# A change to a kernel

A Trainium2 kernel in raw Bass. Each change is traced through the code before it is run; then its result is given, and at the end why.

## The inputs

From the reference program:

~~~python
D_MODEL = 1024
BATCH = 1
SEQ = 1024
DEPTH = 1
D_MIX = D_MODEL
ROPE_THETA = 500000.0
Q_BLOCK = 128
NSA_HEADS = 8
NSA_KV_GROUPS = 2
NSA_HPG = NSA_HEADS // NSA_KV_GROUPS
NSA_HEAD_DIM = 64
NSA_ROPE_DIM = NSA_HEAD_DIM // 4
CMP_BLOCK = 32
CMP_STRIDE = 16
CMP_HIDDEN = 4 * NSA_HEAD_DIM
SLC_BLOCK = 64
SLC_TOPK = 16
WINDOW = 512
FORCE_SCORE = 1e9
MLA_HEADS = 8
MLA_NOPE_DIM = 64
MLA_ROPE_DIM = 32
MLA_V_DIM = 64
MLA_Q_RANK = 384
MLA_KV_RANK = 256
D_FF = 2816
ALPHA = (2.0 * DEPTH) ** 0.25
BETA = (8.0 * DEPTH) ** -0.25
N_MOD = 9
EPS = 1e-5
NSA_Q = NSA_HEADS * NSA_HEAD_DIM
NSA_KV = NSA_KV_GROUPS * NSA_HEAD_DIM
NSA_GATE = 3 * NSA_HEADS
IN_SIZES = [NSA_Q] + [NSA_KV] * 6 + [NSA_GATE, MLA_Q_RANK, MLA_KV_RANK, MLA_ROPE_DIM]
D_IN = sum(IN_SIZES)
kernel_name = "hymba_nsa_mla_macaron_deepnorm_adaln"
_drawn_inputs = setup_inputs
def setup_inputs(seed: int = 0) -> dict:
    key = jax.random.key(seed)
    ks = jax.random.split(key, 24)
    n = lambda k, shape, s: jax.random.normal(k, shape, jnp.float32) * s
    L = DEPTH
    return {
        "x": n(ks[0], (BATCH, SEQ, D_MODEL), 1.0),
        "c": n(ks[1], (BATCH, D_MODEL), 1.0),
        "w_ada": n(ks[2], (L, D_MODEL, N_MOD * D_MODEL), 0.25 * D_MODEL ** -0.5),
        "b_ada": n(ks[3], (L, N_MOD * D_MODEL), 0.01),
        "ln_g": 1.0 + n(ks[4], (L, 3, D_MODEL), 0.02),
        "ln_b": n(ks[5], (L, 3, D_MODEL), 0.02),
        "ffn1_wg": n(ks[6], (L, D_MODEL, D_FF), D_MODEL ** -0.5),
        "ffn1_wu": n(ks[7], (L, D_MODEL, D_FF), D_MODEL ** -0.5),
        "ffn1_wd": n(ks[8], (L, D_FF, D_MODEL), BETA * D_FF ** -0.5),
        "w_in": n(ks[9], (L, D_MODEL, D_IN), D_MODEL ** -0.5),
        "cmp_k_pos": n(ks[10], (L, CMP_BLOCK, NSA_HEAD_DIM), 0.02),
        "cmp_k_w1": n(ks[11], (L, CMP_BLOCK * NSA_HEAD_DIM, CMP_HIDDEN), (CMP_BLOCK * NSA_HEAD_DIM) ** -0.5),
        "cmp_k_w2": n(ks[12], (L, CMP_HIDDEN, NSA_HEAD_DIM), CMP_HIDDEN ** -0.5),
        "cmp_v_pos": n(ks[13], (L, CMP_BLOCK, NSA_HEAD_DIM), 0.02),
        "cmp_v_w1": n(ks[14], (L, CMP_BLOCK * NSA_HEAD_DIM, CMP_HIDDEN), (CMP_BLOCK * NSA_HEAD_DIM) ** -0.5),
        "cmp_v_w2": n(ks[15], (L, CMP_HIDDEN, NSA_HEAD_DIM), CMP_HIDDEN ** -0.5),
        "mla_q_norm": 1.0 + n(ks[16], (L, MLA_Q_RANK), 0.02),
        "mla_kv_norm": 1.0 + n(ks[17], (L, MLA_KV_RANK), 0.02),
        "mla_w_uq": n(ks[18], (L, MLA_Q_RANK, MLA_HEADS * (MLA_NOPE_DIM + MLA_ROPE_DIM)), MLA_Q_RANK ** -0.5),
        "mla_w_ukv": n(ks[19], (L, MLA_KV_RANK, MLA_HEADS * (MLA_NOPE_DIM + MLA_V_DIM)), MLA_KV_RANK ** -0.5),
        "w_out": n(ks[20], (L, D_MIX, D_MODEL), BETA * D_MIX ** -0.5),
        "ffn2_wg": n(ks[21], (L, D_MODEL, D_FF), D_MODEL ** -0.5),
        "ffn2_wu": n(ks[22], (L, D_MODEL, D_FF), D_MODEL ** -0.5),
        "ffn2_wd": n(ks[23], (L, D_FF, D_MODEL), BETA * D_FF ** -0.5),
    }
def setup_inputs(seed=0):
    import zlib
    import numpy as np
    out = dict(_drawn_inputs(seed))
    spreads = {}
    factors = {'b_ada': 7.767,
     'cmp_k_pos': 50.813,
     'cmp_k_w1': 3.713,
     'cmp_k_w2': 3.694,
     'cmp_v_pos': 64.0,
     'mla_q_norm': 8.0,
     'mla_kv_norm': 8.0}
    for name, (base, spread) in spreads.items():
        noise = np.random.default_rng([zlib.crc32(name.encode()), seed]).standard_normal(out[name].shape)
        drawn = base * np.exp(spread * noise) if base else spread * noise
        out[name] = __import__('jax').numpy.asarray(drawn.astype(out[name].dtype))
    for name, factor in factors.items():
        out[name] = (out[name] * factor).astype(out[name].dtype)
    return out
~~~

## The kernel

This version passes the check below. Parts that the changes do not touch are left out, as marked.

~~~python
from contextlib import ExitStack
import concourse.bass as bass
from concourse import mybir
F32 = mybir.dt.float32
F32R = mybir.dt.float32r
ALU = mybir.AluOpType
ACT = mybir.ActivationFunctionType
AX = mybir.AxisListType.X
P = 128
HALF = 512
T = 1024
D = 1024
TT = T // P
DC = D // P
D_FF = 2816
FC = D_FF // P
N_MOD = 9
ALPHA = 2.0 ** 0.25
EPS = 1e-5
HD = 64
HEADS = 8
GROUPS = 2
# ... lines 23 to 41 left out
CMP_PAD = 64
CMP_STRIDE = 16
CMP_BLOCK = 32
CMP_PAIRS = CMP_BLOCK // 2
CMP_HIDDEN = 4 * HD
WINDOW_BLOCKS = 4
MASKED = -1e30
NO_KEY = -1e20
class Scope:
    finished = []
    def __init__(self, nc, stage, side="left"):
        self.nc, self.stage, self.side, self.stack, self.sems = nc, stage, side, ExitStack(), []
# ... lines 54 to 59 left out
    def sb(self, name, shape, dt=F32):
        return self.stack.enter_context(self.nc.sbuf_tensor(f"{self.stage}_{name}", shape, dt, side=self.side))
    def ps(self, name, shape):
        return self.stack.enter_context(self.nc.psum_tensor(f"{self.stage}_{name}", shape, F32))
    def sem(self, name):
        self.sems.append(self.nc.alloc_semaphore(f"{self.stage}_{name}"))
        return self.sems[-1]
    def block(self):
        return self.stack.enter_context(self.nc.Block())
def constants(nc, ident, ones):
    with Scope(nc, "const") as s:
        filled = s.sem("filled")
        block = s.block()
        @block.gpsimd
        def _(pool):
            pool.memset(ones[:, :], 1.0)
            pool.memset(ident[:, :], 0.0).then_inc(filled, 1)
# ... lines 77 to 79 left out
def modulation(nc, c, w_ada, b_ada, x, ones, x_sb, shift, scale, gate_dram):
    with Scope(nc, "mod") as s:
# ... lines 82 to 86 left out
        part = s.sb("part", [P, N_MOD, D])
        cols = s.ps("cols", [P, 6, DC])
# ... lines 89 to 92 left out
        block = s.block()
        w_src = w_ada[0].rearrange("(p k) n -> p k n", k=DC)
        @block.sync
        def _(sp):
            sp.dma_start(c_col[:, :], c.rearrange("b (p k) -> (b p) k", k=DC)).then_inc(c_in, 16)
            sp.wait_ge(zeroed, 1)
            sp.dma_start(part[0:1, :, :], b_ada.rearrange("l (v n) -> l v n", n=D)).then_inc(b_in, 16)
# ... lines 100 to 113 left out
        def _(pool):
            pool.memset(part[:, :, :], 0.0).then_inc(zeroed, 1)
        @block.scalar
        def _(act):
# ... lines 118 to 124 left out
            for n in range(3):
                f = half_one[n]
                act.activation(gate[0:1, n, :], rows[0:1, 2 * n:2 * n + 2, :].rearrange("p a b -> p (a b)"),
                               ACT.Copy, scale=f, bias=f).then_inc(gate_made, 1)
        @block.vector
        def _(dve):
            dve.wait_ge(silu_done, 1)
            dve.wait_ge(b_in, 16)
            def weigh(v):
                for k in range(DC):
# ... lines 135 to 138 left out
                    dve.scalar_tensor_tensor(out=acc, in0=w[:, k, :], scalar=silu_c[:, k:k + 1], in1=acc,
                                             op0=ALU.mult, op1=ALU.add).then_inc(w_used, 1)
# ... lines 141 to 155 left out
def modulated_transpose(nc, stage, x_sb, shift, scale, ident, u_hi, u_lo, spill=None):
    with Scope(nc, stage) as s:
        u = s.sb("u", [P, 2, HALF])
        tp = s.ps("tp", [P, 4, HALF])
        turned, placed, hi_done, lo_done = s.sem("turned"), s.sem("placed"), s.sem("hi_done"), s.sem("lo_done")
        block = s.block()
# ... lines 162 to 170 left out
        def _(pe):
            for n, (c, h) in enumerate(units):
# ... lines 173 to 176 left out
                t.then_inc(turned, 1)
        @block.scalar
        def _(act):
            for n, (c, h) in enumerate(units):
                act.wait_ge(turned, n + 1)
# ... lines 182 to 185 left out
                else:
                    made = act.activation(u[:, n % 2, :], tp[:, n % 4, :], ACT.Identity, scale=scale[:, c:c + 1],
                                          bias=shift[:, c:c + 1])
# ... lines 189 to 193 left out
        def _(dve):
            for n, (c, h) in enumerate(units):
                dve.wait_ge(placed, n + 1)
                hi = u_hi[:, c, h * HALF:(h + 1) * HALF]
                dve.tensor_copy(hi, u[:, n % 2, :]).then_inc(hi_done, 1)
                dve.wait_ge(hi_done, n + 1)
                dve.tensor_tensor(u_lo[:, c, h * HALF:(h + 1) * HALF], u[:, n % 2, :], hi.bitcast(F32),
                                  ALU.subtract).then_inc(lo_done, 1)
def swiglu(nc, stage, wg, wu, wd, gate_dram, x_sb, u_hi, u_lo):
    with Scope(nc, stage) as s:
# ... lines 204 to 213 left out
        g_ps = s.ps("g_ps", [P, T])
        u_ps = s.ps("u_ps", [P, T])
        y_ps = s.ps("y_ps", [P, 2, D])
# ... lines 217 to 222 left out
        block = s.block()
# ... lines 224 to 226 left out
        def steps(eng, one, tail=None):
# ... lines 228 to 239 left out
        def _(sp):
# ... lines 241 to 250 left out
            steps(sp, load)
        @block.scalar
        def _(act):
            def hi_of(k, f, source, done):
                if after_first(f):
                    act.wait_ge(done, f * (TT if k == "d" else 1))
                act.activation(flat(hi[k]), source, ACT.Copy).then_inc(hi_ready[k], 1)
            def hidden(f, parity):
# ... lines 259 to 261 left out
                act.activation(h_hi[:, parity, :], h_f32[:, :], ACT.Copy).then_inc(h_hi_ready, 1)
            def step(f, parity):
# ... lines 264 to 276 left out
            steps(act, step)
            hidden(FC - 1, (FC - 1) % 2)
        @block.vector
        def _(dve):
            def lo_of(k, f, source):
                dve.wait_ge(hi_ready[k], f + 1)
                dve.tensor_tensor(flat(lo[k]), source, flat(hi[k]).bitcast(F32), ALU.subtract).then_inc(split[k], 1)
            def hidden(f, parity):
# ... lines 285 to 295 left out
                dve.tensor_tensor(h_lo[:, parity, :], h_f32[:, :], h_hi[:, parity, :].bitcast(F32),
                                  ALU.subtract).then_inc(h_split, 1)
            def add_down(f):
                for i in range(TT):
                    dve.wait_ge(y_done, f * TT + i + 1)
                    dve.tensor_tensor(x_sb[:, i, :], x_sb[:, i, :], y_ps[:, i % 2, :], ALU.add).then_inc(y_added, 1)
            def step(f, parity):
# ... lines 303 to 311 left out
            steps(dve, step)
# ... lines 313 to 315 left out
        def _(pe):
            def project(k, out, f, done):
                pe.wait_ge(split[k], f + 1)
                for c in range(DC):
                    for n, (w, u) in enumerate(((hi[k], u_hi), (hi[k], u_lo), (lo[k], u_hi))):
                        for h in range(2):
                            last = pe.matmul(out[:, h * HALF:(h + 1) * HALF], w[:, c, :], u[:, c, h * HALF:(h + 1) * HALF],
                                             start=(c == 0 and n == 0), stop=(c == DC - 1 and n == 2))
                last.then_inc(done, 1)
            def down(f, parity):
                pe.wait_ge(split["d"], f + 1)
                pe.wait_ge(h_split, f + 1)
                for i in range(TT):
                    if not (isinstance(f, int) and f == 0 and i < 2):
                        pe.wait_ge(y_added, f * TT + i - 1)
                    for n, (h, w) in enumerate(((h_hi, hi["d"]), (h_hi, lo["d"]), (h_lo, hi["d"]))):
                        for e in range(2):
                            last = pe.matmul(y_ps[:, i % 2, e * HALF:(e + 1) * HALF], h[:, parity, i * P:(i + 1) * P],
                                             flat(w)[:, e * HALF:(e + 1) * HALF], start=(n == 0), stop=(n == 2))
                    last.then_inc(y_done, 1)
            def step(f, parity):
# ... lines 337 to 344 left out
            steps(pe, step)
            down(FC - 1, (FC - 1) % 2)
def layer_norm(nc, stage, x_sb, g_dram, b_dram, out_dram=None):
    with Scope(nc, stage) as s:
# ... lines 349 to 356 left out
        step, scaled, shifted, stored = s.sem("step"), s.sem("scaled"), s.sem("shifted"), s.sem("stored")
        normed = s.sem("normed")
        block = s.block()
# ... lines 360 to 369 left out
        def _(dve):
            dve.memset(eps[:, :], EPS).then_inc(eps_set, 1)
            for i in range(TT):
                for h in range(2):
                    dve.bn_stats(stats[:, i, h, :], x_sb[:, i, h * HALF:(h + 1) * HALF]).then_inc(step, 1)
            for i in range(TT):
                dve.wait_ge(step, 2 * (i + 1))
                dve.bn_aggr(mv[:, i, :], stats[:, i, :, :].rearrange("p h s -> p (h s)")).then_inc(measured, 1)
            dve.wait_ge(rooted, 1)
            dve.reciprocal(rstd[:, :], std[:, :]).then_inc(step, 1)
            dve.wait_ge(step, 2 * TT + 1)
            for i in range(TT):
                dve.tensor_scalar(x_sb[:, i, :], x_sb[:, i, :], mv[:, i, 0:1], rstd[:, i:i + 1], ALU.subtract,
# ... lines 383 to 388 left out
                dve.tensor_tensor(x_sb[:, i, :], x_sb[:, i, :], b_row[:, :], ALU.add).then_inc(shifted, 1)
        @block.scalar
        def _(act):
            act.wait_ge(measured, TT)
            act.wait_ge(eps_set, 1)
            act.activation(std[:, :], mv[:, :, 1], ACT.Sqrt, bias=eps[:, 0:1]).then_inc(rooted, 1)
def project(nc, stage, w_dram, width, blocks, u_hi, u_lo, out, gate_dram=None):
    slots = 4
    with Scope(nc, stage) as s:
# ... lines 398 to 400 left out
        if gate_dram is not None:
            gate = s.sb("gate", [P, blocks * width])
        acc = s.ps("acc", [P, TT, HALF])
# ... lines 404 to 406 left out
        block = s.block()
# ... lines 408 to 415 left out
        def steps(eng, one):
            one(0)
            with eng.Fori(1, blocks - 1) as n:
                one(n)
            one(blocks - 1)
        if blocks == 2:
            def steps(eng, one):
# ... lines 423 to 425 left out
        def per_block(split_chunk, take):
            def one(n):
                for c in range(slots, DC):
                    split_chunk(n, c)
                more = not isinstance(n, int) or n < blocks - 1
# ... lines 431 to 438 left out
        def _(sp):
            if gate_dram is not None:
                sp.dma_start(gate[:, :], gate_dram.to_broadcast([P, blocks * width])).then_inc(gate_in, 16)
# ... lines 442 to 447 left out
            steps(sp, load)
        @block.scalar
        def _(act):
            def make_hi(n, c):
# ... lines 452 to 458 left out
                act.activation(hi[:, k, :], raw[:, k, :], ACT.Copy).then_inc(hi_ready, 1)
            def take(n):
                if gate_dram is None:
                    for i in range(TT):
                        act.wait_ge(row_done, n * TT + i + 1)
                        act.activation(out[:, i, bass.ds(n * width, width)], acc[:, i, 0:width],
                                       ACT.Copy).then_inc(taken, 1)
            for c in range(slots):
                make_hi(0, c)
            steps(act, per_block(make_hi, take))
        @block.vector
        def _(dve):
            def make_lo(n, c):
# ... lines 472 to 477 left out
                dve.tensor_tensor(lo[:, k, :], raw[:, k, :], hi[:, k, :].bitcast(F32), ALU.subtract).then_inc(split, 1)
            def take(n):
                if gate_dram is not None:
                    for i in range(TT):
                        dve.wait_ge(row_done, n * TT + i + 1)
                        at = out[:, i, bass.ds(n * width, width)]
                        dve.tensor_tensor(at, at, acc[:, i, 0:width], ALU.add).then_inc(taken, 1)
# ... lines 485 to 488 left out
            steps(dve, per_block(make_lo, take))
        @block.tensor
        def _(pe):
            def one(n):
                for c in range(DC):
                    pe.wait_ge(split, n * DC + c + 1)
                    for i in range(TT):
                        if c == 0 and later(n, 0):
                            pe.wait_ge(taken, (n - 1) * TT + i + 1)
                        for m, (u, w) in enumerate(((u_hi, hi), (u_hi, lo), (u_lo, hi))):
# ... lines 499 to 504 left out
            steps(pe, one)
def rope_rows(dve, at, heads, half, cos, sin, tmp, ticks):
    sem, n = ticks
# ... lines 508 to 517 left out
    dve.tensor_tensor(x1, a, b, ALU.subtract).then_inc(sem, 1)
    dve.tensor_tensor(x2, c, d, ALU.add).then_inc(sem, 1)
# ... lines 520 to 524 left out
        block = s.block()
# ... lines 526 to 538 left out
def sparse_keys(nc, stage, h, ident, k_hi, k_lo, v, x2):
    with Scope(nc, stage) as s:
        tp = s.ps("tp", [P, 4, HALF])
        turned, hi_done, lo_done, moved = s.sem("turned"), s.sem("hi_done"), s.sem("lo_done"), s.sem("moved")
        v_hi_done = s.sem("v_hi_done")
        block = s.block()
        keys = [(br, half) for br in range(2) for half in range(2)]
# ... lines 546 to 548 left out
        def _(pe):
            for n, (kind, half) in enumerate(keys + tokens):
                col = col_k[kind] if n < len(keys) else col_c[kind]
                if n >= 4:
                    pe.wait_ge(lo_done, 4 * (n - 3))
                for i in range(4):
                    t = pe.transpose(tp[:, n % 4, i * P:(i + 1) * P], h[:, 4 * half + i, col:col + P], ident[:, :])
                t.then_inc(turned, 1)
        @block.scalar
        def _(act):
            for n, (br, half) in enumerate(keys):
                act.wait_ge(turned, n + 1)
                for g in range(GROUPS):
                    for place in range(2):
                        act.activation(k_hi[place * HD:(place + 1) * HD, br, g, half * HALF:(half + 1) * HALF],
                                       tp[g * HD:(g + 1) * HD, n % 4, :], ACT.Copy).then_inc(hi_done, 1)
            for br in range(2):
                for g in range(GROUPS):
                    rows = h[:, :, col_v[br] + g * HD:col_v[br] + (g + 1) * HD]
                    act.activation(v[:, br, g, :, 0:HD], rows, ACT.Copy).then_inc(v_hi_done, 1)
            for n, (kv, half) in enumerate(tokens):
                act.wait_ge(turned, len(keys) + n + 1)
                for g in range(GROUPS):
                    for odd in range(2):
                        act.activation(x2[odd * HD:(odd + 1) * HD, kv, g, half * 256:(half + 1) * 256],
                                       tp[g * HD:(g + 1) * HD, n % 4, odd::2], ACT.Copy).then_inc(moved, 1)
        @block.vector
        def _(dve):
            for n, (br, half) in enumerate(keys):
                for g in range(GROUPS):
                    dve.wait_ge(hi_done, 4 * n + 2 * g + 2)
                    for place in range(2):
                        cols = slice(half * HALF, (half + 1) * HALF)
                        same = k_hi[g * HD:(g + 1) * HD, br, g, cols]
                        dve.tensor_tensor(k_lo[place * HD:(place + 1) * HD, br, g, cols], tp[g * HD:(g + 1) * HD, n % 4, :],
                                          same.bitcast(F32), ALU.subtract).then_inc(lo_done, 1)
            for n, (br, g) in enumerate((br, g) for br in range(2) for g in range(GROUPS)):
                dve.wait_ge(v_hi_done, n + 1)
                rows = h[:, :, col_v[br] + g * HD:col_v[br] + (g + 1) * HD]
                dve.tensor_tensor(v[:, br, g, :, HD:2 * HD], rows, v[:, br, g, :, 0:HD].bitcast(F32), ALU.subtract)
def compress(nc, stage, x2, pos, w1, w2, k_hi, k_lo, v):
    with Scope(nc, stage) as s:
        blocks = s.sb("blocks", [P, 2, CMP_PAIRS, GROUPS, CMP_PAD])
# ... lines 592 to 595 left out
        hid_ps = s.ps("hid_ps", [P, 2, 2, HALF])
        out_ps = s.ps("out_ps", [P, 3, HALF])
        w_in, w2_in, pos_in, padded = s.sem("w_in"), s.sem("w2_in"), s.sem("pos_in"), s.sem("padded")
        placed, hid_done, gelu_done, out_done = s.sem("placed"), s.sem("hid_done"), s.sem("gelu_done"), s.sem("out_done")
        hi_done = s.sem("hi_done")
        block = s.block()
# ... lines 602 to 612 left out
        def _(pool):
            pool.memset(blocks[:, :, :, :, N_CMP:CMP_PAD], 0.0).then_inc(padded, 1)
        @block.vector
        def _(dve):
            dve.wait_ge(pos_in, 32)
            for kv in range(2):
                for a in range(CMP_PAIRS):
                    tokens = x2[:, kv, :, a:a + 8 * (N_CMP - 1) + 1:8]
                    dve.tensor_scalar(blocks[:, kv, a, :, 0:N_CMP], tokens, pos_sb[:, kv, a:a + 1], None,
                                      ALU.add).then_inc(placed, 1)
            dve.wait_ge(hi_done, 1)
            keys = out_ps[:, 0, 0:GROUPS * CMP_PAD].rearrange("p (g n) -> p g n", g=GROUPS)
            dve.tensor_tensor(k_lo[:, :, :], keys, k_hi[:, :, :].bitcast(F32), ALU.subtract)
            for g in range(GROUPS):
                dve.wait_ge(hi_done, 2 + g)
                dve.tensor_tensor(v[0:CMP_PAD, g, HD:2 * HD], out_ps[0:CMP_PAD, 1 + g, 0:HD],
                                  v[0:CMP_PAD, g, 0:HD].bitcast(F32), ALU.subtract)
        @block.tensor
        def _(pe):
            pe.wait_ge(padded, 1)
            for kv in range(2):
                pe.wait_ge(w_in, 32)
                for m in range(2):
                    for a in range(CMP_PAIRS):
                        pe.wait_ge(placed, kv * CMP_PAIRS + a + 1)
                        last = pe.matmul(hid_ps[:, kv, m, 0:GROUPS * CMP_PAD], w1_sb[:, kv, a, m * P:(m + 1) * P],
                                         blocks[:, kv, a, :, :].rearrange("p g n -> p (g n)"),
# ... lines 640 to 643 left out
            for m in range(2):
                last = pe.matmul(out_ps[:, 0, 0:GROUPS * CMP_PAD], w2_sb[:, 0, m, :], hidden[:, 0, m, :],
# ... lines 646 to 648 left out
            for g in range(GROUPS):
                for m in range(2):
                    last = pe.matmul(out_ps[0:CMP_PAD, 1 + g, 0:HD], hidden[:, 1, m, g * CMP_PAD:(g + 1) * CMP_PAD],
# ... lines 652 to 654 left out
        def _(act):
# ... lines 656 to 661 left out
            keys = out_ps[:, 0, 0:GROUPS * CMP_PAD].rearrange("p (g n) -> p g n", g=GROUPS)
            act.activation(k_hi[:, :, :], keys, ACT.Copy).then_inc(hi_done, 1)
            for g in range(GROUPS):
                act.wait_ge(out_done, 2 + g)
                act.activation(v[0:CMP_PAD, g, 0:HD], out_ps[0:CMP_PAD, 1 + g, 0:HD], ACT.Copy).then_inc(hi_done, 1)
def masks(nc, stage, ident, ident_r, causal, window, compressed):
    with Scope(nc, stage) as s:
# ... lines 669 to 671 left out
        block = s.block()
# ... lines 673 to 684 left out
        def _(dve):
            dve.tensor_copy(ident_r[:, :], ident[:, :])
# ... lines 687 to 690 left out
def latents(nc, stage, h, ident, q_norm, kv_norm, q_hi, q_lo, kv_hi, kv_lo):
    with Scope(nc, stage) as s:
        g_col = s.sb("g_col", [P, 5])
        square = s.sb("square", [P, Q_RANK])
        sums = s.sb("sums", [P, 2, TT])
# ... lines 696 to 698 left out
        u = s.sb("u", [P, 2, HALF])
        tp = s.ps("tp", [P, 4, HALF])
        g_in, eps_set, summed, rooted, inverted = (s.sem(x) for x in ("g_in", "eps_set", "summed", "rooted", "inverted"))
        scaled, turned, placed, hi_done, lo_done = (s.sem(x) for x in ("scaled", "turned", "placed", "hi_done", "lo_done"))
        block = s.block()
# ... lines 704 to 711 left out
        def _(act):
            count = 0
            for n, (col, rank) in enumerate(sides):
                for i in range(TT):
                    if count:
                        act.wait_ge(summed, count)
                    act.activation(square[:, 0:rank], h[:, i, col:col + rank], ACT.Square,
                                   accum_out=sums[:, n, i:i + 1]).then_inc(summed, 1)
# ... lines 720 to 722 left out
            for n, (col, rank) in enumerate(sides):
                act.activation(root[:, n, :], sums[:, n, :], ACT.Sqrt, scale=1.0 / rank, bias=eps[:, 0:1]).then_inc(rooted, 1)
            act.wait_ge(g_in, 32)
            for m, (n, c, half) in enumerate(units):
                act.wait_ge(turned, m + 1)
                if m >= 2:
                    act.wait_ge(lo_done, m - 1)
                act.activation(u[:, m % 2, :], tp[:, m % 4, :], ACT.Copy, scale=g_col[:, 3 * n + c:3 * n + c + 1]).then_inc(placed, 1)
        @block.vector
        def _(dve):
# ... lines 733 to 736 left out
            for n, (col, rank) in enumerate(sides):
# ... lines 738 to 740 left out
            for m, (n, c, half) in enumerate(units):
                cols = slice(half * HALF, (half + 1) * HALF)
                hi, lo = ((q_hi, q_lo), (kv_hi, kv_lo))[n]
                dve.wait_ge(placed, m + 1)
                dve.tensor_copy(hi[:, c, cols], u[:, m % 2, :]).then_inc(hi_done, 1)
                dve.wait_ge(hi_done, m + 1)
                dve.tensor_tensor(lo[:, c, cols], u[:, m % 2, :], hi[:, c, cols].bitcast(F32), ALU.subtract).then_inc(lo_done, 1)
        @block.tensor
        def _(pe):
            pe.wait_ge(scaled, 2 * TT)
            for m, (n, c, half) in enumerate(units):
# ... lines 752 to 754 left out
                for i in range(4):
                    t = pe.transpose(tp[:, m % 4, i * P:(i + 1) * P], h[:, 4 * half + i, col:col + P], ident[:, :])
                t.then_inc(turned, 1)
def latent_up(nc, stage, h, w_uq, w_ukv, q_hi, q_lo, kv_hi, kv_lo, ukv_hi, ukv_lo, v):
    with Scope(nc, stage) as s:
# ... lines 760 to 764 left out
        q_ps = s.ps("q_ps", [P, 4, HALF])
        v_ps = s.ps("v_ps", [P, 4, HALF])
        landed, hi_ready, split = s.sem("landed"), s.sem("hi_ready"), s.sem("split")
        v_done, v_hi_done, v_lo_done, q_done, q_taken = (s.sem(x) for x in ("v_done", "v_hi_done", "v_lo_done", "q_done", "q_taken"))
        block = s.block()
        parts = [(ukv_raw, ukv_hi, ukv_lo, 2), (uq_raw, uq_hi, uq_lo, 3)]
# ... lines 771 to 776 left out
        def _(act):
            for m, (raw, hi, lo, chunks) in enumerate(parts):
                act.wait_ge(landed, 16 * (m + 1))
                for c in range(chunks):
                    act.activation(hi[:, c, :], raw[:, c, :], ACT.Copy).then_inc(hi_ready, 1)
            for i in range(TT):
                act.wait_ge(v_done, i + 1)
                act.activation(v[:, :, i, 0:HD], v_ps[:, i % 4, :].rearrange("p (h d) -> p h d", d=HD), ACT.Copy).then_inc(v_hi_done, 1)
            for n in range(2 * TT):
# ... lines 786 to 788 left out
                act.activation(at, q_ps[:, n % 4, 0:half_q], ACT.Copy, scale=MLA_SCALE).then_inc(q_taken, 1)
        @block.vector
        def _(dve):
            n = 0
            for raw, hi, lo, chunks in parts:
                for c in range(chunks):
                    n += 1
                    dve.wait_ge(hi_ready, n)
                    dve.tensor_tensor(lo[:, c, :], raw[:, c, :], hi[:, c, :].bitcast(F32), ALU.subtract).then_inc(split, 1)
            for i in range(TT):
                dve.wait_ge(v_hi_done, i + 1)
                dve.tensor_tensor(v[:, :, i, HD:2 * HD], v_ps[:, i % 4, :].rearrange("p (h d) -> p h d", d=HD),
                                  v[:, :, i, 0:HD].bitcast(F32), ALU.subtract).then_inc(v_lo_done, 1)
        @block.tensor
        def _(pe):
            pe.wait_ge(split, 2)
            for i in range(TT):
# ... lines 806 to 808 left out
                for c in range(2):
                    for m, (a, w) in enumerate(((kv_hi, ukv_hi), (kv_hi, ukv_lo), (kv_lo, ukv_hi))):
# ... lines 811 to 814 left out
            for n in range(2 * TT):
# ... lines 816 to 818 left out
                for c in range(3):
                    for m, (a, w) in enumerate(((q_hi, uq_hi), (q_hi, uq_lo), (q_lo, uq_hi))):
                        last = pe.matmul(q_ps[:, n % 4, 0:half_q], a[:, c, i * P:(i + 1) * P],
                                         w[:, c, e * half_q:(e + 1) * half_q], start=(c == 0 and m == 0), stop=(c == 2 and m == 2))
                last.then_inc(q_done, 1)
def rope_latent(nc, stage, h, table):
    with Scope(nc, stage) as s:
        half = ROPE_M // 2
        tmp = s.sb("tmp", [P, 4, HEADS * half])
        ticks = s.sem("ticks")
        block = s.block()
        @block.vector
        def _(dve):
            count = (ticks, 0)
            for i in range(TT):
# ... lines 834 to 839 stand in the diff
        self.keys = keys
        self.first_row = first_row
        self.key_of = key_of
        self.widths = widths
        self.mask_of = mask_of
        self.value_of = value_of
        self.out = out
        self.adds = adds
        self.gate = gate
        self.before = before
def attend(nc, stage, units, staging, ident, ident_r):
# ... lines 851 to 879 stand in the diff
        factor_g = s.sb("factor_g", [P, 4])
# ... lines 881 to 909 stand in the diff
                    for c0 in range(0, w, HALF):
                        c1 = min(c0 + HALF, w)
                        products = u.key_of(k, c0, c1 - c0)
                        for m, (q, key) in enumerate(products):
                            last = pe.matmul(scores[:, row % 2, c0:c1], q, key, start=(m == 0), stop=(m == len(products) - 1))
                            if m == 0:
                                for at, mask in u.mask_of(k):
                                    if c0 <= at < c1:
                                        pe.matmul(scores[:, row % 2, at:at + u.keys], ident_r[:, :], mask, start=False, stop=False)
                    last.then_inc(scored, 1)
                elif kind == "turn":
# ... lines 921 to 967 stand in the diff
        @block.vector
        def _(dve):
            guards = 0
# ... lines 971 to 979 stand in the diff
                    at = neg_max[:, n % 2, k:k + 1]
                    top = dve.reduce_max(at, scores[:, row % 2, 0:u.widths[k]], AX, negate=True)
                    if u.keys == CMP_PAD:
                        top.then_inc(guarded, 1)
                        guards += 1
                        dve.wait_ge(guarded, guards)
                        top = dve.tensor_scalar(at, at, -NO_KEY, None, ALU.min)
                    top.then_inc(maxed, 1)
# ... lines 988 to 1005 stand in the diff
                        dve.tensor_tensor(factor_g[:, :], factor[:, :], u.gate, ALU.mult).then_inc(tail, 1)
                        dve.wait_ge(tail, 3 * n + 3)
# ... lines 1008 to 1014 stand in the diff
                        guards += 1
                        dve.wait_ge(guarded, guards)
                        dve.tensor_tensor(u.out, u.out, weighted[:, :, :], ALU.add).then_inc(fin, 1)
                    else:
                        dve.tensor_tensor(u.out, joined[:, :, :], wide, ALU.mult).then_inc(fin, 1)
def sparse_attention(nc, stage, h, k_hi, k_lo, v, kc_hi, kc_lo, vc, gates, ident, ident_r, causal, window, compressed):
    with Scope(nc, stage) as s:
        q = s.sb("q", [P, 2, HPG, P], F32R)
        class Staging:
            def places(self, t, side):
                for odd in range(2):
                    own, other = slice(odd * HD, (odd + 1) * HD), slice((1 - odd) * HD, (2 - odd) * HD)
                    rows = side[own, 0:2 * P].rearrange("p (a n) -> p a n", a=2)
                    yield rows, q[own, t % 2, odd::2, :], q[other, t % 2, odd::2, :]
            def pe(self, pe, t, side):
                g, i = divmod(t, TT)
                for pair in range(2):
                    col = COL_Q + (g * HPG + 2 * pair) * HD
                    last = pe.transpose(side[:, pair * P:(pair + 1) * P], h[:, i, col:col + P], ident[:, :])
                return last
            def act(self, act, t, side):
                for rows, hi, lo in self.places(t, side):
                    last = act.activation(hi, rows, ACT.Copy, scale=NSA_SCALE)
                return last
            def dve(self, dve, t, side):
                for rows, hi, lo in self.places(t, side):
# ... lines 1041 to 1049 stand in the diff
            gate = gates[:, i, g * HPG * 3 + (1, 2, 0)[branch]:(g + 1) * HPG * 3:3]
            at = (g * TT + i) % 2
            if branch == 2:
                blocks, keys, base = [0], CMP_PAD, 0
                kh, kl = kc_hi[:, g, :], kc_lo[:, g, :]
                mask = [(0, compressed[:, i, :])]
                value = lambda j: vc[0:CMP_PAD, g, :]
            else:
                blocks = list(range(max(0, i - WINDOW_BLOCKS) if branch == 1 else 0, i + 1))
                keys, base = P, blocks[0] * P
                kh, kl = k_hi[:, branch, g, :], k_lo[:, branch, g, :]
                mask = [((len(blocks) - 1) * P, causal[:, :])]
                if branch == 1 and i >= WINDOW_BLOCKS:
                    mask.append((0, window[:, :]))
                value = lambda j: v[:, branch, g, j, :]
            def key_of(r, c0, w):
                return [(q[:, at, r, :], k[:, base + c0:base + c0 + w]) for k in (kh, kl)]
            return Unit(blocks, keys, lambda j: 0, key_of, [len(blocks) * keys] * 4, lambda r: mask, value, out,
                        branch > 0, gate, [g * TT + i] if branch == 0 else [])
        units = [unit(g, i, b) for g in range(GROUPS) for i in range(TT) for b in range(3)]
        attend(nc, stage + "a", units, Staging(), ident, ident_r)
def latent_attention(nc, stage, h, kv_hi, kv_lo, ukv_hi, ukv_lo, v, ident, ident_r, causal):
    with Scope(nc, stage) as s:
        k_hi = s.sb("k_hi", [P, 2, T], F32R)
        k_lo = s.sb("k_lo", [P, 2, T], F32R)
        q_hi = s.sb("q_hi", [P, 2, HALF], F32R)
        q_lo = s.sb("q_lo", [P, 2, HALF], F32R)
        class Staging:
            def pe(self, pe, what, side):
                if what[0] == "k":
                    _, head, half = what
                    for c in range(2):
                        for m, (w, a) in enumerate(((ukv_hi, kv_hi), (ukv_hi, kv_lo), (ukv_lo, kv_hi))):
                            last = pe.matmul(side[:, :], w[:, c, head * P:(head + 1) * P], a[:, c, half * HALF:(half + 1) * HALF],
                                             start=(c == 0 and m == 0), stop=(c == 1 and m == 2))
                    return last
                for r in range(4):
                    if what[0] == "q":
                        _, head, half = what
                        rows = h[:, 4 * half + r, COL_QM + head * MD:COL_QM + (head + 1) * MD]
                    else:
                        rows = h[:, 4 * what[1] + r, COL_KR - HD:COL_KR + ROPE_M]
                    last = pe.transpose(side[0:MD, r * P:(r + 1) * P], rows, ident[:, :])
                return last
            def places(self, what, side):
                if what[0] == "q":
                    _, head, half = what
                    return [(side[0:MD, :], q_hi[0:MD, half, :], q_lo[0:MD, half, :])]
                cols = slice(what[-1] * HALF, (what[-1] + 1) * HALF)
                if what[0] == "k":
                    b = what[1] % 2
                    return [(side[0:HD, :], k_hi[0:HD, b, cols], k_lo[0:HD, b, cols])]
                return [(side[HD:MD, :], k_hi[HD:MD, b, cols], k_lo[HD:MD, b, cols]) for b in range(2)]
            def act(self, act, what, side):
                for rows, hi, lo in self.places(what, side):
                    last = act.activation(hi, rows, ACT.Copy)
                return last
            def dve(self, dve, what, side):
# ... lines 1108 to 1116 stand in the diff
            col = COL_QM + head * HD
            out = h[:, 4 * half:4 * half + 4, col:col + HD]
            def key_of(r, c0, w):
                rows = slice(r * P, (r + 1) * P)
                hi, lo = q_hi[0:MD, half, rows], q_lo[0:MD, half, rows]
                return [(hi, k_hi[0:MD, b, c0:c0 + w]), (hi, k_lo[0:MD, b, c0:c0 + w]), (lo, k_hi[0:MD, b, c0:c0 + w])]
            before = [("k", head, half), ("q", head, half)]
            if head == 0:
                before = [("r", half)] + before
            widths = [(4 * half + r + 1) * P for r in range(4)]
            return Unit(blocks, P, lambda j: max(0, j - 4 * half), key_of, widths,
                        lambda r: [((4 * half + r) * P, causal[:, :])], lambda j: v[:, head, j, :], out, False, None, before)
        units = [unit(head, half) for head in range(HEADS) for half in range(2)]
        attend(nc, stage + "a", units, Staging(), ident, ident_r)
# ... lines 1131 to 1133 left out
        block = s.block()
# ... lines 1135 to 1141 left out
        block = s.block()
# ... lines 1143 to 1147 left out
        block = s.block()
# ... lines 1149 to 1155 left out
def layer(nc, x, c, w_ada, b_ada, ln_g, ln_b, ffn1_wg, ffn1_wu, ffn1_wd, w_in, cmp_k_pos, cmp_k_w1, cmp_k_w2,
# ... lines 1157 to 1159 left out
    gate_dram = nc.dram_tensor("gate_rows", [3, D], F32, kind="Internal").ap()
    x_dram = nc.dram_tensor("x_rows", [T, D], F32, kind="Internal").ap()
    norm_rows = lambda n: (ln_g[0, n:n + 1, :], ln_b[0, n:n + 1, :])
    with Scope(nc, "all") as a:
        ident = a.sb("ident", [P, P])
# ... lines 1165 to 1174 left out
        constants(nc, ident, ones)
        masks(nc, "masks", ident, ident_r, causal, window, compressed)
        load_rows(nc, "tables", [(table[:, :, :], rope_table)])
        with ExitStack() as h_alive:
            with Scope(nc, "mix_in", side="right") as r:
# ... lines 1180 to 1183 left out
                modulated_transpose(nc, "turn1", x_sb, shift[:, 0, :], scale[:, 0, :], ident, u_hi, u_lo)
                swiglu(nc, "ffn1", ffn1_wg, ffn1_wu, ffn1_wd, gate_dram[0:1, :], x_sb, u_hi, u_lo)
                layer_norm(nc, "norm1", x_sb, *norm_rows(0))
                modulated_transpose(nc, "turn2", x_sb, shift[:, 1, :], scale[:, 1, :], ident, u_hi, u_lo, (x_dram, x_out))
# ... lines 1188 to 1193 left out
            with Scope(nc, "sparse") as b:
# ... lines 1195 to 1200 left out
                with Scope(nc, "compress") as t:
                    x2 = t.sb("x2", [P, 2, GROUPS, HALF])
                    sparse_keys(nc, "keys", h, ident, k_hi, k_lo, v, x2)
                    compress(nc, "cmp", x2, (cmp_k_pos, cmp_v_pos), (cmp_k_w1, cmp_v_w1), (cmp_k_w2, cmp_v_w2),
                             kc_hi, kc_lo, vc)
                sparse_attention(nc, "nsa", h, k_hi, k_lo, v, kc_hi, kc_lo, vc, gates, ident, ident_r, causal, window,
                                 compressed)
            with Scope(nc, "latent") as b:
# ... lines 1209 to 1213 left out
                with Scope(nc, "queries") as t:
                    q_hi = t.sb("q_hi", [P, 3, T], F32R)
                    q_lo = t.sb("q_lo", [P, 3, T], F32R)
                    latents(nc, "rms", h, ident, mla_q_norm, mla_kv_norm, q_hi, q_lo, kv_hi, kv_lo)
                    latent_up(nc, "up", h, mla_w_uq, mla_w_ukv, q_hi, q_lo, kv_hi, kv_lo, ukv_hi, ukv_lo, v)
                rope_latent(nc, "rope2", h, table)
                latent_attention(nc, "mla", h, kv_hi, kv_lo, ukv_hi, ukv_lo, v, ident, ident_r, causal)
# ... lines 1221 to 1227 left out
            modulated_transpose(nc, "turn3", h, None, None, ident, u_hi, u_lo)
        project(nc, "out", w_out[0], HALF, 2, u_hi, u_lo, x_sb, gate_dram[1:2, :])
        layer_norm(nc, "norm2", x_sb, *norm_rows(1))
        modulated_transpose(nc, "turn4", x_sb, shift[:, 2, :], scale[:, 2, :], ident, u_hi, u_lo)
# ... lines 1232 to 1237 left out
def rope_rows_table():
    import numpy as np
    parts = []
    for width in (ROPE_N, ROPE_M):
# ... lines 1242 to 1244 left out
        parts += [np.cos(angle), np.sin(angle)]
    return np.concatenate(parts, axis=1).astype(np.float32)
def kernel(**inputs):
# ... lines 1248 to 1253 left out
    args = [nc.dram_tensor(name, a.shape, mybir.dt.from_np(a.dtype), kind="ExternalInput").ap() for name, a in arrays.items()]
    out = nc.dram_tensor("out_x", (1, T, D), F32, kind="ExternalOutput").ap()
# ... lines 1256 to 1258 left out
~~~

## The check

Each version is built for the chip and then run in the instruction-level simulator with its race detector on. The run must end, and the outputs must be finite and agree with the reference within bounds. A version can fail by a data race, a semaphore race, a deadlock, NaN or inf, wrong values, a read of memory that it has not written, or a refusal by the build. The simulator fills memory that was never written with NaN and refuses most reads of bytes that still belong to an earlier tile.

## Change 1, to the kernel above

~~~diff
--- before.py
+++ after.py
@@ -834,6 +834,8 @@
                 cos, sin = table[:, i, ROPE_N:ROPE_N + half], table[:, i, ROPE_N + half:ROPE_N + 2 * half]
                 at = h[:, i, COL_QM:COL_QM + HEADS * MD].rearrange("p (h d) -> p h d", d=MD)[:, :, HD:MD]
                 count = rope_rows(dve, at, HEADS, half, cos, sin, tmp, count)
+RING = 3
+LAG = 2
 class Unit:
     def __init__(self, blocks, keys, first_row, key_of, widths, mask_of, value_of, out, adds, gate, before):
         self.blocks = blocks
@@ -851,29 +853,35 @@
     steps = []
     def ahead(n):
         return [("stage", n, x) for x in units[n].before] + [("score", n, r) for r in range(4)]
+    turned = []
+    def applied_block(which):
+        n, k = which
+        if k == 0 and n:
+            steps.append(("finish", n - 1, 0))
+        steps.append(("apply", n, k))
     steps += ahead(0)
     for n, u in enumerate(units):
         later = ahead(n + 1) if n + 1 < len(units) else []
         for k in range(len(u.blocks)):
             steps.append(("turn", n, k))
-            if k == 0 and n:
-                steps.append(("finish", n - 1, 0))
             share = -(-len(later) // (len(u.blocks) - k))
             steps += later[:share]
             later = later[share:]
-            if k:
-                steps.append(("apply", n, k - 1))
-        steps.append(("apply", n, len(u.blocks) - 1))
+            turned.append((n, k))
+            if len(turned) > LAG:
+                applied_block(turned.pop(0))
+    for block in turned:
+        applied_block(block)
     steps.append(("finish", len(units) - 1, 0))
+    ring_no = {x: m for m, x in enumerate(x for x in steps if x[0] in ("turn", "stage", "finish"))}
+    hi_no = {x: m for m, x in enumerate(x for x in steps if x[0] in ("turn", "stage"))}
     turn_no = {x: m for m, x in enumerate(x for x in steps if x[0] == "turn")}
-    side_no = {x: m for m, x in enumerate(x for x in steps if x[0] in ("stage", "finish"))}
-    stage_no = {x: m for m, x in enumerate(x for x in steps if x[0] == "stage")}
     with Scope(nc, stage) as s:
         exps = s.sb("exps", [P, 2, 4, T])
-        sums = s.sb("sums", [P, 2, 4])
+        sums = s.sb("sums", [P, 4, 4])
         neg_max = s.sb("neg_max", [P, 2, 4])
-        turned_hi = s.sb("turned_hi", [P, 2, HALF], F32R)
-        turned_lo = s.sb("turned_lo", [P, 2, HALF], F32R)
+        turned_hi = s.sb("turned_hi", [P, RING, HALF], F32R)
+        turned_lo = s.sb("turned_lo", [P, RING, HALF], F32R)
         out_sb = s.sb("out_sb", [P, 4, P])
         floor = s.sb("floor", [P, 4])
         factor = s.sb("factor", [P, 4])
@@ -881,29 +889,27 @@
         joined = s.sb("joined", [P, 4, HD])
         weighted = s.sb("weighted", [P, 4, HD])
         scores = s.ps("scores", [P, 2, T])
-        turn_ps = s.ps("turn_ps", [P, 2, HALF])
+        ring = s.ps("ring", [P, RING, HALF])
         out_ps = s.ps("out_ps", [P, HALF])
-        side_ps = s.ps("side_ps", [P, HALF])
         scored, maxed, exped, guarded = s.sem("scored"), s.sem("maxed"), s.sem("exped"), s.sem("guarded")
-        turn_done, turn_hi, turn_split = s.sem("turn_done"), s.sem("turn_hi"), s.sem("turn_split")
+        ring_full, hi_done, ring_free = s.sem("ring_full"), s.sem("hi_done"), s.sem("ring_free")
         applied, out_moved = s.sem("applied"), s.sem("out_moved")
-        side_done, side_hi, side_free = s.sem("side_done"), s.sem("side_hi"), s.sem("side_free")
         tail, fin = s.sem("tail"), s.sem("fin")
         block = s.block()
+        bank_of = lambda step: ring[:, ring_no[step] % RING, :] if step in ring_no else None
         @block.tensor
         def _(pe):
             for step in steps:
                 kind, n, k = step
                 u = units[n]
-                if kind in ("stage", "finish"):
-                    m = side_no[step]
-                    if m:
-                        pe.wait_ge(side_free, m)
+                bank = bank_of(step)
+                if step in ring_no and ring_no[step] >= RING:
+                    pe.wait_ge(ring_free, ring_no[step] - RING + 1)
                 if kind == "stage":
-                    staging.pe(pe, k, side_ps).then_inc(side_done, 1)
+                    staging.pe(pe, k, bank).then_inc(ring_full, 1)
                 elif kind == "score":
                     row = 4 * n + k
-                    pe.wait_ge(side_free, staging.needed(step, steps, side_no))
+                    pe.wait_ge(ring_free, ring_no[[x for x in steps if x[0] == "stage" and x[1] <= n][-1]] + 1)
                     if row >= 2:
                         pe.wait_ge(exped, row - 1)
                     w = u.widths[k]
@@ -921,47 +927,46 @@
                     j = turn_no[step]
                     first = u.first_row(u.blocks[k])
                     pe.wait_ge(exped, 4 * n + 4)
-                    if j >= 2:
-                        pe.wait_ge(turn_split, j - 1)
                     for r in range(first, 4):
-                        last = pe.transpose(turn_ps[0:u.keys, j % 2, r * P:(r + 1) * P],
+                        last = pe.transpose(bank[0:u.keys, r * P:(r + 1) * P],
                                             exps[:, n % 2, r, k * u.keys:(k + 1) * u.keys], ident[:, :])
-                    last.then_inc(turn_done, 1)
+                    last.then_inc(ring_full, 1)
                 elif kind == "apply":
                     j = turn_no[("turn", n, k)]
                     cols = slice(u.first_row(u.blocks[k]) * P, HALF)
-                    pe.wait_ge(turn_split, j + 1)
+                    pe.wait_ge(ring_free, ring_no[("turn", n, k)] + 1)
                     if k == 0 and n:
                         pe.wait_ge(out_moved, n)
                     for m, part in enumerate((turned_hi, turned_lo)):
-                        last = pe.matmul(out_ps[:, cols], u.value_of(u.blocks[k]), part[0:u.keys, j % 2, cols],
+                        last = pe.matmul(out_ps[:, cols], u.value_of(u.blocks[k]), part[0:u.keys, j % RING, cols],
                                          start=(k == 0 and m == 0), stop=(k == len(u.blocks) - 1 and m == 1))
                     last.then_inc(applied, 1)
                 else:
                     pe.wait_ge(out_moved, n + 1)
                     for r in range(4):
-                        last = pe.transpose(side_ps[:, r * P:(r + 1) * P], out_sb[:, r, :], ident[:, :])
-                    last.then_inc(side_done, 1)
+                        last = pe.transpose(bank[:, r * P:(r + 1) * P], out_sb[:, r, :], ident[:, :])
+                    last.then_inc(ring_full, 1)
         @block.scalar
         def _(act):
             for step in steps:
                 kind, n, k = step
                 u = units[n]
+                bank = bank_of(step)
                 if kind == "stage":
-                    act.wait_ge(side_done, side_no[step] + 1)
-                    staging.act(act, k, side_ps).then_inc(side_hi, 1)
+                    act.wait_ge(ring_full, ring_no[step] + 1)
+                    staging.act(act, k, bank).then_inc(hi_done, 1)
                 elif kind == "score":
                     row = 4 * n + k
                     act.wait_ge(maxed, row + 1)
                     act.activation(exps[:, n % 2, k, 0:u.widths[k]], scores[:, row % 2, 0:u.widths[k]], ACT.Exp,
-                                   bias=neg_max[:, n % 2, k:k + 1], accum_out=sums[:, n % 2, k:k + 1]).then_inc(exped, 1)
+                                   bias=neg_max[:, n % 2, k:k + 1], accum_out=sums[:, n % 4, k:k + 1]).then_inc(exped, 1)
                 elif kind == "turn":
                     j = turn_no[step]
                     cols = slice(u.first_row(u.blocks[k]) * P, HALF)
-                    act.wait_ge(turn_done, j + 1)
-                    if j >= 2:
-                        act.wait_ge(applied, j - 1)
-                    act.activation(turned_hi[0:u.keys, j % 2, cols], turn_ps[0:u.keys, j % 2, cols], ACT.Copy).then_inc(turn_hi, 1)
+                    act.wait_ge(ring_full, ring_no[step] + 1)
+                    if j >= RING:
+                        act.wait_ge(applied, j - RING + 1)
+                    act.activation(turned_hi[0:u.keys, j % RING, cols], bank[0:u.keys, cols], ACT.Copy).then_inc(hi_done, 1)
                 elif kind == "apply" and k == len(u.blocks) - 1:
                     act.wait_ge(applied, turn_no[("turn", n, k)] + 1)
                     act.activation(out_sb[:, :, :].rearrange("p r c -> p (r c)"), out_ps[:, :], ACT.Copy).then_inc(out_moved, 1)
@@ -971,9 +976,10 @@
             for step in steps:
                 kind, n, k = step
                 u = units[n]
+                bank = bank_of(step)
                 if kind == "stage":
-                    dve.wait_ge(side_hi, stage_no[step] + 1)
-                    staging.dve(dve, k, side_ps).then_inc(side_free, 1)
+                    dve.wait_ge(hi_done, hi_no[step] + 1)
+                    staging.dve(dve, k, bank).then_inc(ring_free, 1)
                 elif kind == "score":
                     row = 4 * n + k
                     dve.wait_ge(scored, row + 1)
@@ -988,18 +994,18 @@
                 elif kind == "turn":
                     j = turn_no[step]
                     cols = slice(u.first_row(u.blocks[k]) * P, HALF)
-                    dve.wait_ge(turn_hi, j + 1)
-                    dve.tensor_tensor(turned_lo[0:u.keys, j % 2, cols], turn_ps[0:u.keys, j % 2, cols],
-                                      turned_hi[0:u.keys, j % 2, cols].bitcast(F32), ALU.subtract).then_inc(turn_split, 1)
+                    dve.wait_ge(hi_done, hi_no[step] + 1)
+                    dve.tensor_tensor(turned_lo[0:u.keys, j % RING, cols], bank[0:u.keys, cols],
+                                      turned_hi[0:u.keys, j % RING, cols].bitcast(F32), ALU.subtract).then_inc(ring_free, 1)
                 elif kind == "finish":
                     if n:
                         dve.wait_ge(fin, n)
-                    dve.tensor_scalar(floor[:, :], sums[:, n % 2, :], 1e-30, None, ALU.max).then_inc(tail, 1)
+                    dve.tensor_scalar(floor[:, :], sums[:, n % 4, :], 1e-30, None, ALU.max).then_inc(tail, 1)
                     dve.wait_ge(tail, 3 * n + 1)
                     dve.reciprocal(factor[:, :], floor[:, :]).then_inc(tail, 1)
-                    dve.wait_ge(side_done, side_no[step] + 1)
-                    parts = side_ps[:, :].rearrange("p (r a d) -> p r d a", a=2, d=HD)
-                    dve.tensor_reduce(joined[:, :, :], parts, AX, ALU.add).then_inc(side_free, 1)
+                    dve.wait_ge(ring_full, ring_no[step] + 1)
+                    parts = bank[:, :].rearrange("p (r a d) -> p r d a", a=2, d=HD)
+                    dve.tensor_reduce(joined[:, :, :], parts, AX, ALU.add).then_inc(ring_free, 1)
                     dve.wait_ge(tail, 3 * n + 2)
                     by = factor
                     if u.gate is not None:
@@ -1008,7 +1014,7 @@
                         by = factor_g
                     else:
                         dve.sem_inc(tail, 1)
-                    dve.wait_ge(side_free, side_no[step] + 1)
+                    dve.wait_ge(ring_free, ring_no[step] + 1)
                     wide = by[:, :].unsqueeze(2).to_broadcast([P, 4, HD])
                     if u.adds:
                         dve.tensor_tensor(weighted[:, :, :], joined[:, :, :], wide, ALU.mult).then_inc(guarded, 1)
@@ -1041,9 +1047,6 @@
                     last = dve.scalar_tensor_tensor(out=lo, in0=rows, scalar=NSA_SCALE, in1=hi.bitcast(F32),
                                                     op0=ALU.mult, op1=ALU.subtract)
                 return last
-            def needed(self, step, steps, side_no):
-                tiles = [x for x in steps if x[0] == "stage" and x[1] <= step[1]]
-                return side_no[tiles[-1]] + 1
         def unit(g, i, branch):
             col = COL_Q + g * HPG * HD
             out = h[:, i, col:col + HPG * HD].rearrange("p (r d) -> p r d", d=HD)
@@ -1108,9 +1111,6 @@
                 for rows, hi, lo in self.places(what, side):
                     last = dve.tensor_tensor(lo, rows, hi.bitcast(F32), ALU.subtract)
                 return last
-            def needed(self, step, steps, side_no):
-                own = [x for x in steps if x[0] == "stage" and x[1] <= step[1]]
-                return side_no[own[-1]] + 1
         def unit(head, half):
             blocks = list(range(4 * half + 4))
             b = head % 2
~~~

### Trace

1. The diff, in order.
- New constants `RING = 3` and `LAG = 2`.
- Step list: a queue `turned` delays each apply by two turned blocks. `finish` of unit n-1 moves from just after turn (n,0) to just before apply (n,0). `ring_no` and `hi_no` replace `side_no` and `stage_no`.
- SBUF: `sums` goes from 2 to 4 slots. `turned_hi` and `turned_lo` go from 2 to 3 slots. `exps` and `neg_max` stay at 2.
- PSUM: `turn_ps` (2 banks) and `side_ps` (1) become `ring` (3).
- Semaphores: `ring_full`, `hi_done`, `ring_free` replace six others.
- PE, ACT and DVE: stage, turn and finish use `bank`. Waits count in ring order, `applied` waits use RING, and sums are indexed with `n % 4`.
- Both `needed` methods go. The score wait computes the same thing inline.

2. Space. PSUM: `scores` is [P,2,1024] fp32, 4 banks; `ring` 3, `out_ps` 1, total 8 of 8. Each ring slot is 512 fp32, one whole bank. SBUF grows by two slots of 2048 bytes plus 32 bytes per partition, about 4 KiB. The other buffers' shapes are partly left out, so no total can be formed.

3. The step list by hand for sparse attention. Blocks per unit: i=0 gives 1, 1, 1 for units 0, 1, 2. i=1 gives 2, 2, 1 for units 3, 4, 5. `before` is nonempty only on branch 0.
- ahead(0): stage 0, score 0.0 to 0.3.
- n=0: turn 0.0, scores of 1; queue length 1.
- n=1: turn 1.0, scores of 2; length 2.
- n=2: turn 2.0, stage 3, scores of 3; length 3, so apply 0.0.
- n=3, k=0: turn 3.0, share = ceil(4/2) = 2, so score 4.0 and 4.1; then finish 0, apply 1.0.
- n=3, k=1: turn 3.1, score 4.2 and 4.3; finish 1, apply 2.0.

4. Can the ring deadlock? Ring numbers: stage 0 is 0, turns 0 to 2 are 1, 2, 3, stage 3 is 4, turn 3.0 is 5, finish 0 is 6. PE waits `ring_free >= ring_no - 2`: turn 2.0 needs 1, stage 3 needs 2, turn 3.0 needs 3, finish 0 needs 4. DVE raises `ring_free` once per ring step, in the same order. The scores of unit 3 need 5, reached by stage 3 on DVE, which stands earlier. ACT turn j waits `applied >= j - 2`: turn 3.0 (j=3) needs 1, and apply 0.0 stands before it. Generally, before turn j the list holds j-2 applies. PE finish 0 needs `out_moved` 1, raised by ACT in apply 0.0, also earlier. Every wait points backward in one common list, so no cycle forms.

5. Is a ring bank reused too early? `ring_free` comes from the DVE operation that reads the bank after ACT's copy (`dve.wait_ge(hi_done, hi_no[step] + 1)`), or from the finish reduction. ACT performs turns and stages in list order, matching `hi_no`. When number m-3 is freed, both readers are done. Closed.

6. Are turned slots reused early? `turned_hi` slot j%3 is rewritten after `applied >= j - 2`, that is, after apply number j-3, the former user of the slot. `turned_lo` follows `hi_done` of the same j. Apply j waits for that block's `ring_free`. Closed by `act.wait_ge(applied, j - RING + 1)`.

7. Is `exps`, still two slots, safe under the lag? Unit n+2's exponentials need its scores, issued on PE after all turns of unit n. Matmuls complete in program order by the Trainium skill's TensorE page, and ACT's exponential follows `maxed`, which follows `scored`. Only turns read `exps`, and these are not delayed. Closed.

8. Are `out_ps` and `out_sb` safe? Apply (n,0) waits `out_moved >= n`. The copy into `out_sb` for unit n waits for unit n's last apply, which PE issues after finish n-1's transposes. Closed.

9. Does `sums` survive until finish? Slot n%4 is written by ACT:
`accum_out=sums[:, n % 4, k:k + 1]` and read by DVE:
`dve.tensor_scalar(floor[:, :], sums[:, n % 4, :], 1e-30, None, ALU.max)`.
Units 0 and 4 share slot 0. By step 3, scores 4.0 and 4.1 precede finish 0. Their exponentials write columns 0 and 1 of slot 0, while finish 0 reads all four columns for unit 0.

10. Could a wait order the two? Exponential 4.0 (row 16) waits only `maxed >= 17`, raised by DVE's maximum in step score 4.0, before DVE reaches finish 0. Finish 0 then has no wait in front of its read, as `if n:` is false. The last earlier DVE wait is `scored >= 18` for row 17; PE waits there for `exped >= 16`, which covers rows 0 to 15 only. Thus neither "row 16 written before the read" nor "read before row 16 written" is enforced. Row 17 is likewise unordered: ACT starts it once `maxed` is 18, just as DVE proceeds to finish 0. ACT and DVE are independent engines, so this read and write are unordered in the program itself.

11. Does it recur? Finish 1 and finish 2 come while unit 4 or 5 is scored, slots 0 and 1, against slots 1 and 2: safe. Around the group change, units 23 to 26 have one block each. Finish 22 precedes apply 23.0, issued after turn 25.0 and all scores of 26; 26%4 = 22%4 = 2. Finish 23 follows all scores of 27, slot 3 against slot 3. There the old sums are plausibly overwritten, so denominators would also be wrong. The latent part has at least 4 blocks per unit, so finish n-1 comes while only unit n+1 is being scored.

12. Operands. `bank` is a 2-D view sliced as `side_ps` was; the engines reading PSUM are ACT and DVE, the writer PE. The score wait's list has the removed `needed` contents, with `ring_no`. Nothing illegal appears.

13. Weighing. The ring, its counts and the turned slots close. Four `sums` slots are too few for runs of one-block units. The first meeting is finish 0 on DVE against the exponentials of unit 4 on ACT, unordered on every schedule, so the race detector should report it before outputs are compared. Wrong denominators are the second candidate. The forecast is a data race on `sums`.

Verdict before the run: it fails with a data race (chance of passing: 4 in 100).

### Result

The version failed with a data race.

~~~text
RaceCondition: Single-core race (core 0)
WRITE(nsaa_sums) without proper synchronization with prior op READ(nsaa_sums) which is DVE instruction #808, but this WRITE is only synchronized with DVE instructions through #806.
Prior Instruction I-7994 : DVE TensorScalarPtr out=[dt.float32@nsaa_floor_set:[[4, 128], [1, 4]]] in=[dt.float32@nsaa_sums_set:[[16, 128], [1, 4]], 0.000000000000000000000000000001] op0=AluOpType.max reverse0=False op1=AluOpType.bypass reverse1=False apply_transpose=False is_tensor_scalar_addr=False is_scalar_tensor_tensor=False is_tensor_tensor_scan=False negate_second_output=False  update:S[nsaa_tail]++1
Current Instruction I-7015 : ACT Activation wait:S[nsaa_maxed]>=17 out=[dt.float32@nsaa_exps_set:[[8192, 128], [1, 256]], dt.float32@nsaa_sums_set:[[16, 128], [1, 1]]] in=[dt.float32@nsaa_scores_set:[[2048, 128], [1, 256]], dt.float32@nsaa_neg_max_set:[[8, 128], [1, 1]], 1, 0] func=ActivationFunctionType.Exp  update:S[nsaa_exped]++1
~~~

## Trying a fix

Steps 9 and 10 found this: DVE #808 is finish 0's `floor` read of `nsaa_sums`, and the ACT exponential behind `nsaa_maxed` >= 17 is row 16, synchronized only through #806. Step 11's distance of four units calls for five slots at every index.

~~~diff
--- before.py
+++ after.py
@@ -879,5 +879,5 @@
     with Scope(nc, stage) as s:
         exps = s.sb("exps", [P, 2, 4, T])
-        sums = s.sb("sums", [P, 4, 4])
+        sums = s.sb("sums", [P, 5, 4])
         neg_max = s.sb("neg_max", [P, 2, 4])
         turned_hi = s.sb("turned_hi", [P, RING, HALF], F32R)
@@ -960,5 +960,5 @@
                     act.wait_ge(maxed, row + 1)
                     act.activation(exps[:, n % 2, k, 0:u.widths[k]], scores[:, row % 2, 0:u.widths[k]], ACT.Exp,
-                                   bias=neg_max[:, n % 2, k:k + 1], accum_out=sums[:, n % 4, k:k + 1]).then_inc(exped, 1)
+                                   bias=neg_max[:, n % 2, k:k + 1], accum_out=sums[:, n % 5, k:k + 1]).then_inc(exped, 1)
                 elif kind == "turn":
                     j = turn_no[step]
@@ -1001,5 +1001,5 @@
                     if n:
                         dve.wait_ge(fin, n)
-                    dve.tensor_scalar(floor[:, :], sums[:, n % 4, :], 1e-30, None, ALU.max).then_inc(tail, 1)
+                    dve.tensor_scalar(floor[:, :], sums[:, n % 5, :], 1e-30, None, ALU.max).then_inc(tail, 1)
                     dve.wait_ge(tail, 3 * n + 1)
                     dve.reciprocal(factor[:, :], floor[:, :]).then_inc(tail, 1)
~~~

With `LAG = 2`, finish n precedes apply (n+1, 0), so scores reach at most unit n+4. Unit n+5 reuses the slot only after DVE's later maximum raises `maxed`, which orders the read first. The cost is 16 bytes per partition; PSUM and all counts stay. The ring, `exps` and `neg_max` orders close on recounting. A fault hidden behind this first race remains possible but unlikely. Chance of passing: 92 in 100.

The patched version passed the check.

The run confirms that five `sums` slots pass together with the ring, the delayed applies and the other slots; it was not made on a chip. The patch cures the fault: DVE's read of a slot now stands before the maximum that releases the slot's next writer. It adds no wait and gives up no overlap, only 16 bytes per partition. That four slots fail at the group change as well was not tested alone.

## Why change 1 failed

The rule is a write-after-read between two engines: a slot may be rewritten only when the new write is ordered behind the old read. Here the only order comes from DVE's own program, when `finish` stands before the maximum of the next unit in that slot. Before the change `finish` n stood right after turn (n+1,0), ahead of every score of unit n+2, so two slots were enough.

A chip would be harmed too. At `finish` 22 DVE has passed `scored >= 108`, and PE had waited for `exped >= 106`, so rows 104 and 105 have already overwritten two columns of slot 2. Those denominators are wrong on any schedule.

The trace in hindsight. Steps 3, 9 and 10 decided it: the place of `finish` 0 in the list, the shared slot and the missing wait hold. Step 11 leaves out unit 28 against `finish` 24, both slot 0. The ring, turned slots and `exps`, closed in steps 4 to 8, pass in the patched version under the simulator. Step 2 formed no SBUF total, because shapes are left out; the build accepted the allocation.

To carry over. When a change delays a consumer in a software pipeline, list the steps for the shortest units and count how many units the producer has passed before the delayed read; every buffer it reads whose reuse no wait guards needs more slots than that distance.
